# A change to a kernel

A Trainium2 kernel in raw Bass. Each change is traced through the code before it is run; then its result is given, and at the end why.

## The inputs

From the reference program:

~~~python
D_MODEL = 1024
BATCH = 1
SEQ = 256
DEPTH = 1
N_MEM = 256
EPS = 1e-6
FOX_HEADS = 8
FOX_HEAD_DIM = 64
FOX_WIDTH = FOX_HEADS * FOX_HEAD_DIM
Q_BLOCK = 128
GDN_HEADS = 4
GDN_HEAD_DIM = 128
GDN_WIDTH = GDN_HEADS * GDN_HEAD_DIM
CONV_WIDTH = 4
CHUNK = 64
MIX_WIDTH = FOX_WIDTH + GDN_WIDTH
IN_PROJ_SIZES = (FOX_WIDTH, FOX_WIDTH, FOX_WIDTH, FOX_HEADS,
                 GDN_WIDTH, GDN_WIDTH, GDN_WIDTH, GDN_WIDTH, GDN_HEADS, GDN_HEADS)
IN_PROJ_WIDTH = sum(IN_PROJ_SIZES)
SPLIT_POINTS = tuple(np.cumsum(IN_PROJ_SIZES)[:-1].tolist())
MEM_HEADS = 4
MEM_HEAD_DIM = D_MODEL // MEM_HEADS
D_FF = 2816
FFN_RESIDUAL_WEIGHT = 0.5
CONV_WIDTH_2 = D_MODEL
CONV_TAPS = 31
DIFF_HEADS = 8
DIFF_HEAD_DIM = 64
DIFF_V_DIM = 2 * DIFF_HEAD_DIM
QK_WIDTH = DIFF_HEADS * 2 * DIFF_HEAD_DIM
ATTN_WIDTH = DIFF_HEADS * DIFF_V_DIM
ROPE_THETA = 500000.0
ROPE_DIM = DIFF_HEAD_DIM // 4
IN_SIZES = (CONV_WIDTH_2, CONV_WIDTH_2, QK_WIDTH, QK_WIDTH, ATTN_WIDTH, D_MODEL, D_MODEL)
def setup_inputs(seed=0):
    out = dict(first_inputs(seed))
    for name, value in second_inputs(seed + 1).items():
        if name != "x":
            out[name + "_2"] = value
    return out
def setup_inputs(seed=0):
    import zlib
    import numpy as np
    out = dict(_drawn_inputs(seed))
    spreads = {}
    factors = {'ffn1_post_norm': 3.338,
     'gdn_out_norm': 3.304,
     'mix_post_norm': 2.901,
     'mem_pre_norm': 3.858,
     'mem_kv_norm': 2.733,
     'mem_post_norm': 3.343,
     'ffn2_pre_norm': 4.346,
     'ffn2_post_norm': 6.842,
     'norm1_g_2': 6.874,
     'conv_dw_b_2': 64.0,
     'conv_ln_g_2': 43.695,
     'conv_ln_b_2': 64.0,
     'b_pw2_2': 64.0,
     'q_norm_g_2': 8.0,
     'k_norm_g_2': 8.0,
     'lambda_q1_2': 64.0,
     'lambda_k1_2': 64.0,
     'lambda_q2_2': 8.0,
     'lambda_k2_2': 8.0,
     'subln_g_2': 39.775,
     'norm2_g_2': 6.784,
     'router_bias_2': 8.0}
    for name, (base, spread) in spreads.items():
        noise = np.random.default_rng([zlib.crc32(name.encode()), seed]).standard_normal(out[name].shape)
        drawn = base * np.exp(spread * noise) if base else spread * noise
        out[name] = __import__('jax').numpy.asarray(drawn.astype(out[name].dtype))
    for name, factor in factors.items():
        out[name] = (out[name] * factor).astype(out[name].dtype)
    return out
~~~

## The kernel

This version passes the check below. Parts that the changes do not touch are left out, as marked.

~~~python
from contextlib import ExitStack
import math
import numpy as np
import concourse.bass as bass
from concourse import mybir
F32 = mybir.dt.float32
F32R = mybir.dt.float32r
I32 = mybir.dt.int32
ALU = mybir.AluOpType
ACT = mybir.ActivationFunctionType
AX = mybir.AxisListType
P = 128
D = 1024
DC = D // P
S = 256
T = S // P
# ... lines 17 to 20 left out
N_EXP = 64
NS = 4
# ... lines 23 to 28 left out
ARENA = 16448
class Steps:
    def __init__(self, eng, own):
        self.eng, self.own, self.count = eng, own, {}
    def __call__(self, ins, sem=None):
        sem = self.own if sem is None else sem
# ... lines 35 to 39 left out
        self.eng, self.full, self.free, self.n = eng, full, free, 0
    def fill(self):
        if self.n >= 8:
            self.eng.wait_ge(self.free, self.n - 7)
        self.n += 1
        return (self.n - 1) % 8
    def take(self):
        self.n += 1
        self.eng.wait_ge(self.full, self.n)
        return (self.n - 1) % 8
# ... lines 50 to 54 left out
        self.eng, self.full, self.free, self.banks, self.n = eng, full, free, banks, 0
    def fill(self):
        if self.n >= len(self.banks):
            self.eng.wait_ge(self.free, self.n - len(self.banks) + 1)
        self.n += 1
        return self.banks[(self.n - 1) % len(self.banks)]
    def take(self):
        self.n += 1
        self.eng.wait_ge(self.full, self.n)
        return self.banks[(self.n - 1) % len(self.banks)]
# ... lines 65 to 79 left out
def program(nc, A, out, ctx):
    sems = {}
    def sem(name):
        if name not in sems:
            sems[name] = ctx.enter_context(nc.semaphore(name))
        return sems[name]
    def sb(name, shape, dt=F32):
        return ctx.enter_context(nc.sbuf_tensor(name, shape, dt))
    ring = [sb(f"ring{i}", [P, SLOT]) for i in range(NS)]
    wide = [r[:, 0:DC * 512].rearrange("p (c n) -> p c n", c=DC) for r in ring]
    down = [r[:, DC * 512:SLOT].rearrange("p (f n) -> p f n", f=2) for r in ring]
    h = sb("h", [P, T, D])
    xn = sb("xn", [P, T, D])
    xT = sb("xT", [P, DC, S])
    ident = sb("ident", [P, P])
# ... lines 95 to 108 left out
    arena = sb("arena", [P, ARENA])
    ps = [ctx.enter_context(nc.psum_tensor(f"bank{i}", [P, 512], F32)) for i in range(8)]
# ... lines 111 to 118 left out
    def carve(start, *shape):
        end = start + int(np.prod(shape))
        assert end <= ARENA, (start, shape)
        return view(arena, start, shape), end
    def every(ap, *shape):
        for _ in shape:
# ... lines 125 to 129 left out
    psum_full, psum_free = sem("psum_full"), sem("psum_free")
# ... lines 131 to 141 left out
    release = []
    handed = []
    passed = []
    class Pe:
# ... lines 146 to 149 left out
        def slot(self):
            b = self.block
            self.block += 1
            self.eng.wait_ge(loaded[b % NS], 16 * LOADS * (b // NS + 1))
            return b % NS
# ... lines 155 to 157 left out
        def leave_out(self, n):
            self.q.n += n
            self.eng.sem_inc(psum_full, n)
        def released(self):
            release.append((psum_full, self.q.n))
    class Vec:
# ... lines 164 to 183 left out
        def taken_back(self):
            self.eng.wait_ge(psum_free, self.do.count[psum_free.name])
        def give_back(self, n):
            self.eng.sem_inc(psum_free, n)
# ... lines 188 to 196 left out
    class Act:
# ... lines 198 to 207 left out
        def take(self):
            b, full = passed[self.own]
            self.own += 1
            self.eng.wait_ge(psum_full, full)
            return b
        def taken(self):
            self.eng.wait_ge(psum_free, passed[self.own - 1][1])
# ... lines 215 to 220 left out
        def full(self, hand):
            self.eng.wait_ge(psum_full, hand[1])
# ... lines 223 to 285 left out
    def vec_to_features_shared(v, dst, chunks, gain=None, shift=None):
        for c in range(0, chunks, 2):
# ... lines 288 to 300 left out
            ins.then_inc(psum_free, 1)
            v.do.count[psum_free.name] += 1
        v.taken_back()
    def act_to_features(a, dst, chunks, gain=None, shift=None):
        for c in range(2, chunks, 4):
            b = a.take()
            if gain is None:
                a.eng.activation(dst[:, c:c + 2, :], view(ps[b], 0, (2, S)), ACT.Copy)\
                 .then_inc(psum_free, 1)
            else:
# ... lines 311 to 316 left out
                ins.then_inc(psum_free, 1)
    def pe_tiles_to_features(pe, src, chunks):
        banks = [pe.q.fill() for _ in range(0, chunks, 2)]
        full = pe.q.n
        for t in range(T):
            pe.get()
            for c in range(chunks):
                ins = pe.eng.transpose(ps[banks[c // 2]][:, c % 2 * S + t * P:c % 2 * S + (t + 1) * P],
                                       src(c, t), ident[:])
                if t == T - 1 and c % 2:
                    ins.then_inc(psum_full, 1)
    def pe_to_features(pe, src, chunks):
        for c in range(0, chunks, 2):
# ... lines 330 to 334 left out
            ins.then_inc(psum_full, 1)
# ... lines 336 to 338 left out
    def pe_tokens(pe, lhs, n=512, bias=None):
        w = wide[pe.slot()]
        for t in range(T):
# ... lines 342 to 347 left out
            ins.then_inc(psum_full, 1)
        pe.released()
    def pe_features(pe, rhs):
        w = wide[pe.slot()]
        for f in range(0, 4, 2):
# ... lines 353 to 358 left out
            ins.then_inc(psum_full, 1)
        pe.released()
    def pe_product(pe, lhs):
        for _ in range(2):
# ... lines 363 to 381 left out
    class Sp:
        def __init__(self, eng):
            self.eng, self.block = eng, 0
        def load(self, parts):
            b = self.block
            self.block += 1
            if b >= NS:
                self.eng.wait_ge(*release[b - NS])
            pairs = parts(b % NS)
# ... lines 391 to 420 left out
    def ff_sems(tag):
        return [sem(f"{tag}_{x}") for x in ("gu_full", "silu_set", "hidden_set", "down_done")]
    def ff_weight_sems(tag):
        return [[sem(f"{tag}_{x}{p}") for p in range(3)] for x in ("high_set", "low_set")]
# ... lines 425 to 448 left out
    def pe_ff(pe, tag, n):
        gu_full, _, hidden_set, down_done = ff_sems(tag)
        _, low_set = ff_weight_sems(tag)
# ... lines 452 to 501 left out
    def act_ff(ac, tag, n, base):
        gu_full, silu_set, hidden_set, down_done = ff_sems(tag)
        high_set, _ = ff_weight_sems(tag)
# ... lines 505 to 528 left out
    def vec_ff(v, tag, n, base):
        _, silu_set, hidden_set, down_done = ff_sems(tag)
# ... lines 531 to 624 left out
    SHIFT1, SCALE1, GATE1, SHIFT2, SCALE2, GATE2 = range(6)
    GROUPS4 = 4
    group_heads = sb("group_heads", [P, 1])
# ... lines 628 to 637 left out
    def pe_mod_parts(pe, full, fill):
        for n in range(2):
            w = wide[pe.slot()]
            b = fill()
            for c in range(DC):
                k = c % GROUPS4
                ins = pe.eng.matmul(ps[b][32 * k:32 * (k + 1), :],
                                    cT[:, c:c + 1].to_broadcast([P, 32]), w[:, c, :],
                                    start=c < GROUPS4, stop=c >= DC - GROUPS4)
            ins.then_inc(full, 1)
            yield
    def pe_mods(pe, which):
        pe.eng.wait_ge(c_set, 1)
        for _ in which:
            for _ in pe_mod_parts(pe, mod_full, pe.mods.fill):
                release.append((mod_full, pe.mods.n))
        pe.eng.wait_ge(mod_free, pe.mods.n)
    def act_mods(a):
        def one(k):
            def evict():
                b = a.mods.take()
                a.do(a.eng.activation(mod_parts[:, k // 2, k % 2 * 512:k % 2 * 512 + 512],
                                      ps[b][:], ACT.Copy), mod_free)
            return evict
# ... lines 662 to 681 left out
        v.do(v.eng.scalar_tensor_tensor(s_, s_, 1.0, ada_gain[:, block], ALU.add, ALU.mult))
    def sp_mod(sp, which):
        for n in range(2):
# ... lines 685 to 690 stand in the diff
    GH, GD, CH = 4, 128, 64
    PAD = 3
# ... lines 693 to 699 left out
    def bank_pairs(t, heads):
        banks = bank_heads(t, heads)
        return list(zip(banks[::2], banks[1::2]))
    def mixer():
# ... lines 704 to 746 left out
        ACT_BANKS, VEC_BANKS = (0, 1, 2, 3), (4, 5, 6, 7)
        act_full, act_free = sem("mixer_act_full"), sem("mixer_act_free")
# ... lines 749 to 792 left out
        def pe_part(pe):
# ... lines 794 to 798 left out
            to_act = Banks(pe.eng, act_full, act_free, ACT_BANKS)
            to_vec = Banks(pe.eng, vec_full, vec_free, VEC_BANKS)
            def features(w, f):
# ... lines 802 to 806 left out
                ins.then_inc(act_full, 1)
                if f:
                    release.append((act_full, to_act.n))
            def tokens(w, t):
                b = to_act.fill()
                for c in range(DC):
                    ins = mm(ps[b][:], xT[:, c, t * P:(t + 1) * P], w[:, c, :], start=c == 0,
                             stop=c == DC - 1)
                ins.then_inc(act_full, 1)
                if t:
                    release.append((act_full, to_act.n))
# ... lines 818 to 839 left out
            def scores(t):
                kw = (t + 1) * P
                for pair in bank_pairs(t, FH):
                    banks = [to_vec.fill() for _ in pair]
                    for k, both in enumerate(zip(*pair)):
                        for b, hd in zip(banks, both):
                            r = slice(FD * (hd % 2), FD * (hd % 2 + 1))
                            mm(ps[b][:, k * kw:(k + 1) * kw], fqT[r, hd // 2, t * P:(t + 1) * P],
                               fkT[r, hd // 2, 0:kw], start=True, stop=False)
                        for b, hd in zip(banks, both):
                            r0 = FD * (hd % 2)
                            ins = mm(ps[b][:, k * kw:(k + 1) * kw],
                                     ident[r0:r0 + FH, r0 + hd:r0 + hd + 1].to_broadcast([FH, P]),
                                     nF[hd % 2][:, 0:kw], start=False, stop=True)
                            if hd in (pair[0][-1], pair[1][-1]):
                                ins.then_inc(vec_full, 1)
            def soft_to_keys(t, i):
                def go():
# ... lines 858 to 862 left out
                    ins.then_inc(act_full, 1)
# ... lines 864 to 875 left out
            def fox_to_features(i):
                def go():
# ... lines 878 to 884 left out
                    ins.then_inc(act_full, 1)
# ... lines 886 to 1031 left out
            def product(half):
                for n in range(2):
                    for t in range(T):
# ... lines 1035 to 1038 left out
                        if half:
                            ins.then_inc(psum_full, 1)
# ... lines 1041 to 1054 left out
        def vec_part(v):
# ... lines 1056 to 1064 left out
            def convolve(pair):
                wait(padded_set, pair + 1)
# ... lines 1067 to 1242 left out
        def act_part(a):
# ... lines 1244 to 1253 left out
            def evict(dst, src, how=ACT.Copy, **more):
                do(f(dst, src, how, **more), act_free)
# ... lines 1256 to 1295 left out
            def fox_exps(t):
                wait(max_set, t + 1)
                for hd in range(FH):
                    do(f(tiles[t][:, hd, :], tiles[t][:, hd, :], ACT.Exp,
                         bias=mx[:, t, hd:hd + 1], accum_out=den[:, t, hd:hd + 1]))
                a.eng.sem_inc(exps_set, 1)
            for t in range(T):
                b = mine.take()
                evict(gz[:, t, :], ps[b][:], ACT.Silu)
                a.eng.sem_inc(gz_set, 1)
                fox_exps(t)
            for t in range(T):
                for i in range(0, FH * (t + 1), 4):
                    b = mine.take()
                    evict(softT[t][:, i:i + 4, :], view(ps[b], 0, (4, P)))
# ... lines 1311 to 1313 left out
            for i in range(2):
                b = mine.take()
                evict(xT[:, 2 * i:2 * i + 2, :], view(ps[b], 0, (2, S)))
                a.eng.sem_inc(fox_features, 1)
            wait(squares_set, OF_O)
            do(f(oss, oss, ACT.Sqrt, bias=eps[:], scale=1.0 / GD))
            a.eng.sem_inc(roots_set, 1)
            act_product_norm(a)
        def sp_part(sp):
            ff = by_feature("w_in", FF0, FH)
            gba = by_feature("w_in", GB0, 8)
            sp.load(lambda s: [(wide[s][:, :, 0:8], ff), (wide[s][:, 0:4, 8:16], gba[:, 0:4, :]),
                               (wide[s][:, 4:8, 8:16], gba[:, 4:8, :])])
            for lo in (GQ0, GQ0 + 512, GQ0 + 1024, 0, FK0, FV0, GZ0):
                sp.project("w_in", lo)
            MEM["sp_rows"](sp)
            for lo in (0, 512):
                sp.project("w_out", lo, natural=True)
        return (pe_part, vec_part, act_part, sp_part), pool_part
# ... lines 1333 to 1339 stand in the diff
        val, e = carve(e, T, D)
        qT, e = carve(e, DC, S)
# ... lines 1342 to 1345 left out
        def mem_rows():
            flat = ring[mem_block[0] % NS][:]
            return view(flat, 0, (T, D)), view(flat, T * D, (T, D))
        mem_set, mem_ready = sem("mem_set"), sem("mem_scales_set")
        SQUARES, NORMED, FEATURES = 1, 2, 3
        def pe_transposes(pe, to):
            left = list(range(0, DC, 2))
            def bank():
                if not mem_block:
                    mem_block.append(pe.block)
                    pe.slot()
# ... lines 1357 to 1360 left out
                for k in range(2):
                    for t in range(T):
                        ins = pe.eng.transpose(ps[b][:, k * S + t * P:k * S + (t + 1) * P],
                                               src(c + k, t), ident[:])
                ins.then_inc(to.full, 1)
                if not left:
                    release.append((to.full, to.n))
# ... lines 1368 to 1396 left out
        def sp_rows(sp):
            src = A["mem"].rearrange("b (t p) d -> p (b t) d", p=P)
            sp.load(lambda s: [(view(ring[s][:], 0, (T, D))[:, t, a:b], src[:, t, a:b])
                               for t, a, b in ((0, 0, D), (1, 0, 512), (1, 512, D))])
        def pe_part(pe):
            mm, tr = pe.eng.matmul, pe.eng.transpose
            pe.eng.wait_ge(mem_set, FEATURES)
            for _ in range(2):
                pe_features(pe, memT)
            pe_tokens(pe, memT)
            pe_tiles_to_features(pe, strided(xn), DC)
            w = wide[pe.slot()]
            mine = len(release)
            release.append(None)
            def last_values(t):
# ... lines 1412 to 1415 left out
                ins.then_inc(psum_full, 1)
            last_values(0)
            pe.get()
            for _ in range(2):
                pe_features(pe, xT)
            pe.get()
            for t in range(T):
                for hd in range(0, MH, 2):
# ... lines 1424 to 1427 left out
                            ins = mm(ps[b][:, k * S:(k + 1) * S], qT[:, at, t * P:(t + 1) * P],
                                     kT[:, at, :], start=c == 0, stop=c == HC - 1)
# ... lines 1430 to 1435 stand in the diff
                    b = pe.q.fill()
                    for k in range(2):
                        for m in range(T):
                            n = k * T + m
# ... lines 1440 to 1445 stand in the diff
                for k in range(2):
                    for m in range(T):
# ... lines 1448 to 1450 left out
                ins.then_inc(psum_full, 1)
            pe.get()
            pe.leave_out(LEFT_OUT)
            pe_product(pe, oT)
        def vec_part(v):
            e, do = v.eng, v.do
            vec_norm(v, h)
            def take(dst, n):
                for c in range(0, DC, 2):
                    b = v.q.take()
                    do(e.tensor_copy(dst[:, c:c + 2, :], view(ps[b], 0, (2, S))), psum_free)
            take(kT, 4)
            def values(t, n):
                b = v.q.take()
                do(e.tensor_copy(val[:, t, n * 512:(n + 1) * 512], ps[b][:]), psum_free)
            values(0, 0)
            values(1, 0)
            vec_to_features(v, xT, DC, preg[:, 2])
# ... lines 1469 to 1471 left out
            scale = (MH / D) ** 0.5
            for t in range(T):
                for hd in range(0, MH, 2):
                    b = v.q.take()
                    do(e.tensor_scalar(soft[:, t, hd:hd + 2, :], view(ps[b], 0, (2, S)), scale,
                                       None, ALU.mult), psum_free)
# ... lines 1478 to 1480 left out
            for t in range(T):
                v.answer()
                do(e.reciprocal(den[:, t], den[:, t]))
                do(e.tensor_tensor(soft[:, t], soft[:, t], along(den[:, t], S), ALU.mult))
# ... lines 1485 to 1490 stand in the diff
                    do(e.tensor_copy(
# ... lines 1492 to 1497 stand in the diff
            v.ask()
            cut_ahead["vec"](v)
            vec_product_residual(v)
        def act_part(a):
            act_norm(a, h)
            a.get()
            for t in range(T):
                for hd in range(MH):
                    a.do(a.eng.activation(soft[:, t, hd, :], soft[:, t, hd, :], ACT.Exp,
                                          bias=mx[:, t, hd:hd + 1],
# ... lines 1508 to 1512 left out
        def sp_part(sp):
            for lo in (0, 512):
                sp.project("mem_w_kv", lo)
            for lo in (1024, 1536):
# ... lines 1517 to 1530 stand in the diff
    def vec_gated_product(v, bank, gate, banks_done):
        def gated(t, n):
            at = slice(n * 512, (n + 1) * 512)
            v.do(v.eng.tensor_tensor(xn[:, t, at], bank(t, n)[:], gate[:, at], ALU.mult))
# ... lines 1535 to 1537 left out
        for t in range(T):
            v.eng.wait_ge(banks_done, 2 + t)
            gated(t, 1)
            v.do(v.eng.tensor_tensor(h[:, t], h[:, t], xn[:, t], ALU.add))
            v.ask()
    def hybrid():
        TAPS, MAPS, HD, HEADS = 31, 16, 64, 8
# ... lines 1545 to 1548 left out
        qk, e = carve(e, 2 * T, MAPS, HD)
        val, e = carve(e, T, D)
# ... lines 1551 to 1553 left out
        assert e <= BIAS0
        kT0 = qk_T0 + HEADS * S
        sq = view(arena, kT0, (T, MAPS, HD))
        rot_a, rot_b = (view(arena, kT0 + i * 512, (2 * T, MAPS, 8)) for i in range(2))
        tap_rows = arena[0:TAPS + 3, qk0 + 2048:qk0 + 2048 + D]
        tiles = [view(arena, 0, (MAPS, P)), view(arena, qk0, (MAPS, S))]
        softT = xT[:].rearrange("p c s -> p (c s)").rearrange("p (b q) -> p b q", q=P)
        y_attn = view(arena, qk_T0, (T, D))
# ... lines 1562 to 1568 stand in the diff
        act_full, act_free = sem("hybrid_act_full"), sem("hybrid_act_free")
        vec_full, vec_free = sem("hybrid_vec_full"), sem("hybrid_vec_free")
        ACT_BANKS, VEC_BANKS = (0, 1, 2, 3), (4, 5, 6, 7)
        sig_set, conv_ready, qk_set = sem("conv_gate_set"), sem("conv_ready"), sem("qk_set")
        qk_ready, convT_set = sem("qk_normed"), sem("convT_set")
# ... lines 1574 to 1581 stand in the diff
        f32s = lambda lo, *shape: view(sm, DC * ROWS + lo, shape)
        ss, mx, den = f32s(0, 2 * T, MAPS), f32s(64, T, MAPS), f32s(96, T, MAPS)
        ang, trig, turns = f32s(128, 2, T, 8), f32s(160, 2, T, 8), f32s(192, 2, T, 8)
# ... lines 1585 to 1587 left out
        params_E = sb("hybrid_params", [P, 8 * HD + 8])
# ... lines 1589 to 1592 left out
        pos_i = sb("positions", [P, T], I32)
        params.extend([(qg, A["q_norm_g_2"][0].partition_broadcast(P)),
                       (kg, A["k_norm_g_2"][0].partition_broadcast(P)),
                       (sub_g, A["subln_g_2"][0].partition_broadcast(P)),
                       (pos_i[:], A["positions_2"][0].rearrange("(t p) -> p t", p=P))])
        params.extend((lams[:, i * HD:(i + 1) * HD], A[n][0].partition_broadcast(P))
                      for i, n in enumerate(("lambda_q1_2", "lambda_k1_2", "lambda_q2_2",
                                             "lambda_k2_2")))
        taps_loaded = sem("tap_rows_loaded")
        conv_step = sem("conv_step")
        THETA, ROT = 500000.0, 16
# ... lines 1604 to 1613 stand in the diff
        def pe_part(pe):
            mm, tr = pe.eng.matmul, pe.eng.transpose
            assert pe.q.n % 8 == 4, pe.q.n
            pe_tiles_to_features(pe, strided(xn), DC)
# ... lines 1618 to 1620 left out
            to_act = Banks(pe.eng, act_full, act_free, ACT_BANKS)
            to_vec = Banks(pe.eng, vec_full, vec_free, VEC_BANKS)
            def features(to):
                w = wide[pe.slot()]
                for f in range(0, 4, 2):
                    b = to.fill()
                    for k in range(2):
                        for c in range(DC):
                            ins = mm(ps[b][:, k * S:(k + 1) * S],
                                     w[:, c, (f + k) * P:(f + k + 1) * P], xT[:, c, :],
                                     start=c == 0, stop=c == DC - 1)
                    ins.then_inc(to.full, 1)
                release.append((to.full, to.n))
            def tokens(to, w, lhs, t, bias=None):
                b = to.fill()
                for c in range(DC):
                    ins = mm(ps[b][:], lhs[:, c, t * P:(t + 1) * P], w[:, c, :], start=c == 0,
                             stop=c == DC - 1 and bias is None)
                if bias is not None:
                    ins = mm(ps[b][:], bias[0], bias[1], start=False, stop=True)
                ins.then_inc(to.full, 1)
            def projected(to):
                w = wide[pe.slot()]
                for t in range(T):
                    tokens(to, w, xT, t)
                release.append((to.full, to.n))
            def conv_to_tokens(half):
                wait(conv_ready, half + 1)
                for t in range(T):
                    b = to_act.fill()
                    for k in range(4):
                        ins = tr(ps[b][:, k * P:(k + 1) * P],
                                 acc[:, 4 * half + k, t * P:(t + 1) * P], ident[:])
                    ins.then_inc(act_full, 1)
            def to_features(to, src):
                for c in range(0, DC, 2):
                    b = to.fill()
                    for k in range(2):
                        for t in range(T):
                            ins = tr(ps[b][:, k * S + t * P:k * S + (t + 1) * P],
                                     src(t)[:, (c + k) * P:(c + k + 1) * P], ident[:])
                    ins.then_inc(to.full, 1)
            def scores(t, pairs=slice(0, 4)):
                kw = (t + 1) * P
                for pair in bank_pairs(t, MAPS)[pairs]:
                    banks = [to_vec.fill() for _ in pair]
                    for k, maps in enumerate(zip(*pair)):
                        for b, m in zip(banks, maps):
                            r = slice(HD * (m % 2), HD * (m % 2 + 1))
                            ins = mm(ps[b][:, k * kw:(k + 1) * kw],
                                     qT[r, m // 2, t * P:(t + 1) * P], kT[r, m // 2, 0:kw],
                                     start=True, stop=True)
                            if m in (pair[0][-1], pair[1][-1]):
                                ins.then_inc(vec_full, 1)
            def soft_to_keys(t):
                wait(soft_set, t + 1)
                blocks = [(hd, k) for hd in range(HEADS) for k in range(t + 1)]
                for i in range(0, len(blocks), 4):
                    b = to_vec.fill()
                    for n, (hd, k) in enumerate(blocks[i:i + 4]):
                        ins = tr(ps[b][:, n * P:(n + 1) * P],
                                 tiles[t][:, 2 * hd, k * P:(k + 1) * P], ident[:])
# ... lines 1683 to 1693 left out
            def y_features(t):
                wait(y_set, t + 1)
                src = y_attn[:, t].rearrange("p (q c) -> p c q", c=DC)
                for c0, to in ((0, to_vec), (4, to_act)):
                    b = to.fill()
                    for k in range(4):
                        ins = tr(ps[b][:, k * P:(k + 1) * P], src[:, c0 + k, :], ident[:])
                    ins.then_inc(to.full, 1)
            features(to_vec)
            features(to_act)
            wait(taps_loaded, 64)
            b = to_vec.fill()
            for c in range(DC):
                ins = tr(ps[b][:, c * ROWS:(c + 1) * ROWS], tap_rows[:, c * P:(c + 1) * P],
                         ident[0:ROWS, 0:ROWS])
            ins.then_inc(vec_full, 1)
            features(to_vec)
            features(to_act)
            for _ in range(4):
                projected(to_act)
            conv_to_tokens(0)
            for _ in range(2):
                projected(to_act)
            conv_to_tokens(1)
            for _ in range(2):
                projected(to_act)
            wait(qk_ready, 1)
            to_features(to_vec, lambda t: qk[:, t].rearrange("p m d -> p (m d)"))
            to_features(to_act, lambda t: qk[:, T + t].rearrange("p m d -> p (m d)"))
            wait(ln_ready, 1)
            to_features(to_act, lambda t: convT[:, t])
# ... lines 1725 to 1750 stand in the diff
            tokens(to_vec, w[1], acc, 0, bias[1])
            soft_to_keys(1)
            tokens(to_vec, w[0], acc, 1, bias[0])
            release.append((vec_full, to_vec.n))
            values(1)
            y_features(0)
            tokens(to_vec, w[1], acc, 1, bias[1])
            release.append((vec_full, to_vec.n))
            w = [wide[pe.slot()] for _ in range(2)]
            for t in range(T):
                wait(y_vec, t + 1)
                wait(y_act, t + 1)
                for n in range(2):
                    tokens(to_vec, w[n], xT, t)
                    if t:
                        release.append((vec_full, to_vec.n))
# ... lines 1767 to 1769 left out
            to_act.emptied()
            ring_left.append((vec_free, to_vec.n))
        def vec_part(v):
# ... lines 1773 to 1776 left out
            vec_to_features_shared(v, xT, DC, modT[:, 0], modT[:, 1])
# ... lines 1778 to 1848 left out
            for i in range(2 * T):
                x = qk[:, i]
                do(tt(x, x, along(ss[:, i], HD), ALU.mult))
                do(tt(x, x, every(qg if i < T else kg, MAPS), ALU.mult))
                sin, cos = (every(trig[:, j, i % T], MAPS) for j in range(2))
# ... lines 1854 to 1863 left out
            for t in range(T):
                do(ts(convT[:, t], convT[:, t], mean[:, t:t + 1], var[:, t:t + 1], ALU.add,
                      ALU.mult))
            e.sem_inc(ln_ready, 1)
# ... lines 1868 to 1872 left out
            for t in range(T):
                for maps in bank_heads(t, MAPS):
                    b = mine.take()
                    dst = tiles[t][:, maps[0]:maps[-1] + 1:2, :]
                    got = view(ps[b], 0, (len(maps), (t + 1) * P))
                    if t:
                        do(cp(dst[:, :, 0:P], got[:, :, 0:P]))
                    do(tt(dst[:, :, t * P:], got[:, :, t * P:], every(causal[:], len(maps)),
                          ALU.add), vec_free)
                do(e.tensor_reduce(mx[:, t], tiles[t], AX.X, ALU.max))
                do(ts(mx[:, t], mx[:, t], -HD ** -0.5, None, ALU.mult))
                v.ask()
            def weigh(t):
                kw = (t + 1) * P
# ... lines 1887 to 1897 left out
            def attended(t):
                for c in range(0, D, 512):
# ... lines 1900 to 1905 left out
            def sub_norm(t):
# ... lines 1907 to 1911 left out
                wait(gate_set, 1)
                do(tt(y_attn[:, t], y_attn[:, t], gate_attn[:, t], ALU.mult))
            def conv_part(t, n):
                at = slice(n * 512, (n + 1) * 512)
# ... lines 1916 to 1942 left out
            wait(gate1_set, 2)
# ... lines 1944 to 1957 left out
        def act_part(a):
# ... lines 1959 to 1967 left out
            def evict(dst, src, how=ACT.Copy, **more):
                do(f(dst, src, how, **more), act_free)
# ... lines 1970 to 1980 left out
            def conv_tokens(half):
                for t in range(T):
                    b = mine.take()
                    evict(convT[:, t, half * 512:(half + 1) * 512], ps[b][:],
                          accum_out=sums[:, t, half:half + 1])
                    a.eng.sem_inc(convT_set, 1)
            def value_columns(n):
                for t in range(T):
                    b = mine.take()
                    evict(val[:, t, n * 512:(n + 1) * 512], ps[b][:])
            def gates(dst, n):
                for t in range(T):
                    b = mine.take()
                    evict(dst[:, t, n * 512:(n + 1) * 512], ps[b][:], ACT.Sigmoid)
# ... lines 1995 to 1997 left out
            do(f(ss, ss, ACT.Sqrt, bias=eps[:], scale=1.0 / HD))
# ... lines 1999 to 2002 left out
            for t in range(T):
                do(f(gate_scratch[:], convT[:, t], ACT.Square, bias=mean[:, t:t + 1],
                     accum_out=var[:, t:t + 1]))
            do(f(var, var, ACT.Sqrt, bias=eps[:], scale=1.0 / D))
            a.put()
            gates(gate_conv, 0)
            gates(gate_conv, 1)
            a.eng.dma_start(hybrid_gates[0], gate_conv).then_inc(gate_stored, 16)
            for c in range(0, HEADS, 2):
                b = mine.take()
                evict(kT[:, c:c + 2, :], view(ps[b], 0, (2, S)))
            a.eng.sem_inc(kT_set, 1)
            for c in range(0, DC, 2):
                b = mine.take()
                for k in range(2):
                    do(f(acc[:, c + k, :], ps[b][:, k * S:(k + 1) * S], ACT.Silu,
# ... lines 2019 to 2028 stand in the diff
                    do(f(tiles[t][:, m, :], tiles[t][:, m, :], ACT.Exp, scale=HD ** -0.5,
# ... lines 2030 to 2041 stand in the diff
            wait(gate_stored, 16)
            a.eng.dma_start(gate_conv, hybrid_gates[0]).then_inc(gate_back, 16)
            a.get()
            do(f(oss[:, 0], oss[:, 0], ACT.Sqrt, bias=eps[:], scale=1.0 / P))
            a.put()
            a.get()
            do(f(oss[:, 1], oss[:, 1], ACT.Sqrt, bias=eps[:], scale=1.0 / P))
            a.put()
            for t in range(T):
                b = mine.take()
                evict(xT[:, 4:8, t * P:(t + 1) * P], view(ps[b], 0, (4, P)))
                a.eng.sem_inc(y_act, 1)
        gate_scratch = view(arena, kT0 + 1024, (D,))
# ... lines 2055 to 2061 stand in the diff
                sp.project("w_pw2_2", lo, natural=True)
            for lo in (0, 512):
                sp.project("w_out_2", lo)
# ... lines 2065 to 2067 left out
    def experts():
# ... lines 2069 to 2073 left out
        def rounded(name, start, *shape):
            n = int(np.prod(shape))
            assert start + n <= ARENA
# ... lines 2077 to 2101 left out
        gates, e = carve(e, T, N_EXP)
        scores, e = carve(e, T, N_EXP)
# ... lines 2104 to 2129 left out
        word = sb("step_word", [1, STEPS])
        packed = [x[:].rearrange("p a b -> p (a b)").rearrange("p (c n) -> p c n", c=DC)
                  for x in (xn, xT)]
# ... lines 2133 to 2157 left out
            return (base[0] + 1 + k) % NS
        def pool_part(eng, g, load_bias):
            if not load_bias:
# ... lines 2161 to 2169 stand in the diff
               .then_inc(router_loaded, 16)
        def pe_part(pe):
            mm, tr, wait = pe.eng.matmul, pe.eng.transpose, pe.eng.wait_ge
            for _ in pe_mod_parts(pe, psum_full, pe.q.fill):
                pe.released()
            for left_by in ring_left:
                wait(*left_by)
            pe_tiles_to_features(pe, strided(xn), DC)
# ... lines 2178 to 2180 left out
            for t in range(T):
                for c in range(DC):
                    ins = mm(ps[b][:, t * N_EXP:(t + 1) * N_EXP], xT[:, c, t * P:(t + 1) * P],
                             router[:, c, :], start=c == 0, stop=c == DC - 1)
            mm(ps[b][:, 128:256], ones, tri, start=True, stop=True)
            ins = mm(ps[b][:, 256:258], tri, ones[:, 0:2], start=True, stop=True)
            ins.then_inc(psum_full, 1)
# ... lines 2188 to 2194 stand in the diff
            pe.q.emptied()
            base.append(pe.block)
            s = pe.slot()
            def shared_gu(f, k):
                for c in range(DC):
                    at = slice((2 * k + f) * P, (2 * k + f + 1) * P)
                    ins = mm(ps[4 + f][:, k * S:(k + 1) * S], wide[s][:, c, at], xT[:, c, :],
# ... lines 2202 to 2478 left out
        def act_part(a):
            f, do, wait = a.eng.activation, a.do, a.eng.wait_ge
            act_norm(a, h)
            for n in range(2):
                do(f(parts_F[:, n, :], ps[a.take()][:], ACT.Copy), gate2_parts_set)
                a.eng.sem_inc(psum_free, 1)
# ... lines 2485 to 2491 left out
            for n in range(2):
                f(gate2[:, n * 512:(n + 1) * 512], ps[a.take()][:], ACT.Copy).then_inc(psum_free, 1)
# ... lines 2494 to 2516 left out
        def sp_part(sp):
            sp_mod(sp, GATE2)
            wait = sp.eng.wait_ge
# ... lines 2520 to 2541 left out
            for g, x in enumerate(here):
                wait(*release[base[0] + 1 + g - NS])
# ... lines 2544 to 2566 left out
    def _(eng):
        pe = Pe(eng)
        eng.wait_ge(consts, 1)
        for i, (pe_part, _, _, _) in enumerate(stages):
# ... lines 2571 to 2575 left out
    def _(eng):
# ... lines 2577 to 2579 left out
        for i, (_, vec_part, _, _) in enumerate(stages):
# ... lines 2581 to 2585 left out
    def _(eng):
# ... lines 2587 to 2590 left out
        for i, (_, _, act_part, _) in enumerate(stages):
# ... lines 2592 to 2601 left out
    def _(eng):
# ... lines 2603 to 2656 left out
    def _(eng):
        sp = Sp(eng)
        eng.dma_start(h[:], A["x"].rearrange("b (t p) d -> p (b t) d", p=P)).then_inc(x_loaded, 16)
        for _, _, _, sp_part in stages:
# ... lines 2661 to 2674 left out
~~~

## The check

Each version is built for the chip and then run in the instruction-level simulator with its race detector on. The run must end, and the outputs must be finite and agree with the reference within bounds. A version can fail by a data race, a semaphore race, a deadlock, NaN or inf, wrong values, a read of memory that it has not written, or a refusal by the build. The simulator fills memory that was never written with NaN and refuses most reads of bytes that still belong to an earlier tile. The race detector takes semaphore waits and drains, with what follows from them, as order. Queue order serves between TensorE's matmuls and transposes, except in the row-tile case below; on another engine it does not order a compute instruction's write after an earlier compute instruction's read, whatever the distance. It also counts as data races, when nothing orders them, two engines on one PSUM bank and 32-partition quadrant, reads included; two matmuls from different row tiles of one tiling mode into one bank and quadrant; and two Pool instructions in which different Q7 cores both read or both write the same 16 partitions, the cores being counted from each operand's start partition. A wait on an engine's compute instruction covers its earlier compute instructions. Most reads of SBUF or PSUM bytes last written under another tensor's name are refused, padding included.

## Change 1, to the kernel above

~~~diff
--- before.py
+++ after.py
@@ -685,6 +685,9 @@
             sp.project("w_ada_2", which * D + n * 512)
     gain_order = [n for s, n in zip("ABCD", (
         "ffn1_post_norm", "mix_post_norm", "mem_post_norm", "ffn2_post_norm")) if s in STAGES]
+    BIAS0 = ARENA - D
+    bias_rows, _ = carve(BIAS0, D)
+    gate1_rows = sb("gate1_row_heads", [P, 1])
     STAGE_PARTS = {"A": dense("ffn1", 0, True, SCALE1, SHIFT1),
                    "D": dense("ffn2", 4, False, SCALE2, SHIFT2)}
     FH, FD = 8, 64
@@ -1333,7 +1336,7 @@
     STAGE_PARTS["B"], pool_B = mixer()
     def memory():
         MH, HC = 4, 2
-        LEFT_OUT = 4
+        LEFT_OUT = 2
         memT = view(ring[1][:, DC * 512:SLOT], 0, (DC, S))
         oT, e = carve(0, DC, S)
         kT, e = carve(e, DC, S)
@@ -1430,6 +1433,9 @@
                     ins.then_inc(psum_full, 1)
             last_values(1)
             release[mine] = (psum_full, pe.q.n)
+            gate_parts = pe_mod_parts(pe, psum_full, pe.q.fill)
+            next(gate_parts)
+            pe.released()
             for t in range(T):
                 pe.get()
                 for hd in range(0, MH, 2):
@@ -1440,6 +1446,8 @@
                             ins = tr(ps[b][:, n * P:(n + 1) * P],
                                      soft[:, t, hd + k, m * P:(m + 1) * P], ident[:])
                     ins.then_inc(psum_full, 1)
+            next(gate_parts)
+            pe.released()
             pe.get()
             for c in range(0, DC, 2):
                 b = pe.q.fill()
@@ -1485,6 +1493,10 @@
                 v.feed()
                 if t == 0:
                     values(1, 1)
+            def gate1_part(n):
+                b = v.q.take()
+                do(e.tensor_copy(bias_rows[:, n * 512:(n + 1) * 512], ps[b][:]), psum_free)
+            gate1_part(0)
             for t in range(T):
                 for hd in range(0, MH, 2):
                     b = v.q.take()
@@ -1492,6 +1504,7 @@
                         softT[:, hd:hd + 2, :, t * P:(t + 1) * P].rearrange(
                             "p h m q -> p (h m) q"), view(ps[b], 0, (4, P))), psum_free)
             v.feed()
+            gate1_part(1)
             take(oT, 4)
             v.leave_out(LEFT_OUT)
             v.feed()
@@ -1517,14 +1530,13 @@
                 sp.project("mem_w_kv", lo)
             for lo in (0, 512):
                 sp.project("mem_w_q", lo)
+            sp_mod(sp, GATE1)
             for lo in (0, 512):
                 sp.project("mem_w_o", lo, natural=True)
         ahead = dict(pe_transposes=pe_transposes, vec_scale=vec_scale, act_squares=act_squares,
                      act_scale=act_scale, act_features=act_features, sp_rows=sp_rows)
         return (pe_part, vec_part, act_part, sp_part), ahead
     STAGE_PARTS["C"], MEM = memory()
-    BIAS0 = ARENA - D
-    bias_rows, _ = carve(BIAS0, D)
     bias_loaded = sem("bias_rows_loaded")
     arena_free = sem("stage_E_left_arena")
     ring_left = []
@@ -1562,7 +1574,6 @@
         gate_attn = view(arena, kT0, (T, D))
         gate_conv = view(arena, 0, (T, D))
         gate1 = gainb[0][:]
-        gate_parts = xn[:, 0].rearrange("p (n k) -> p n k", n=2)
         scratch = [xn[:, 1], view(arena, qk0, (D,))]
         gate_stored, gate_back = sem("hybrid_gate_stored"), sem("hybrid_gate_back")
         convT = xn
@@ -1574,8 +1585,7 @@
         ln_ready, silu_set = sem("convT_normed"), sem("conv_silu_set")
         qT_set, kT_set = sem("qT_set"), sem("kT_set")
         soft_set, softT_set = sem("soft_set"), sem("softT_set")
-        parts_set, gate1_set, gate_set = sem("gate1_parts_set"), sem("gate1_set"), \
-            sem("gate_attn_set")
+        gate1_set, gate_set = sem("gate1_set"), sem("gate_attn_set")
         y_set, y_vec, y_act = sem("y_set"), sem("y_features_vec"), sem("y_features_act")
         ROWS = TAPS + 3
         taps = view(sm, 0, (DC, ROWS))
@@ -1604,10 +1614,11 @@
         def pool_part(eng, g, gains_before):
             if gains_before:
                 eng.wait_ge(gain_used, gains_before)
-            g(eng.memset(bias_rows, 0.0))
-            eng.dma_start(bias_rows[0:6], A["b_ada_2"].rearrange("l (j n) -> (l j) n", j=6))\
+            g(eng.tensor_tensor(gate1_rows[:], group_heads[:], ident[:, GATE1 + 1:GATE1 + 2],
+                                ALU.add))
+            eng.dma_start(bias_rows[1:7], A["b_ada_2"].rearrange("l (j n) -> (l j) n", j=6))\
                .then_inc(bias_loaded, 16)
-            eng.dma_start(bias_rows[6:7], A["b_pw2_2"]).then_inc(bias_loaded, 16)
+            eng.dma_start(bias_rows[7:8], A["b_pw2_2"]).then_inc(bias_loaded, 16)
             eng.dma_start(tap_rows[0:TAPS], A["conv_dw_2"][0]).then_inc(taps_loaded, 16)
             for i, name in enumerate(("conv_dw_b_2", "conv_ln_g_2", "conv_ln_b_2")):
                 eng.dma_start(tap_rows[TAPS + i:TAPS + i + 1], A[name]).then_inc(taps_loaded, 16)
@@ -1725,26 +1736,22 @@
             wait(qT_set, 1)
             wait(kT_set, 1)
             scores(0)
-            for _ in pe_mod_parts(pe, act_full, to_act.fill):
-                release.append((act_full, to_act.n))
             w = wide[pe.slot()]
             for t in range(T):
+                tokens(to_act, w, xT, t)
                 scores(1, slice(2 * t, 2 * t + 2))
-                tokens(to_act, w, xT, t)
             release.append((act_full, to_act.n))
-            wait(parts_set, 2)
             wait(bias_loaded, 32)
             for n in range(2):
                 b = to_act.fill()
-                mm(ps[b][:], ident[:, GATE1:GATE1 + 1].to_broadcast([P, P]),
-                   bias_rows[:, n * 512:(n + 1) * 512], start=True, stop=False)
-                mm(ps[b][:], group_heads[:].to_broadcast([P, P]), gate_parts[:, n, :],
-                   start=False, stop=True).then_inc(act_full, 1)
+                mm(ps[b][:], gate1_rows[:].to_broadcast([P, P]),
+                   bias_rows[:, n * 512:(n + 1) * 512], start=True, stop=True)\
+                    .then_inc(act_full, 1)
             projected(to_act)
             soft_to_keys(0)
             wait(silu_set, 1)
             w = [wide[pe.slot()] for _ in range(2)]
-            bias = [(ident[:, 6:7].to_broadcast([P, P]), bias_rows[:, n * 512:(n + 1) * 512])
+            bias = [(ident[:, 7:8].to_broadcast([P, P]), bias_rows[:, n * 512:(n + 1) * 512])
                     for n in range(2)]
             tokens(to_vec, w[0], acc, 0, bias[0])
             values(0)
@@ -2019,10 +2026,6 @@
                          bias=ln_b[:, c + k:c + k + 1], scale=ln_g[:, c + k:c + k + 1]),
                        act_free if k else None)
             a.eng.sem_inc(silu_set, 1)
-            for n in range(2):
-                b = mine.take()
-                evict(gate_parts[:, n, :], ps[b][:])
-                a.eng.sem_inc(parts_set, 1)
             def exps(t):
                 a.get()
                 for m in range(MAPS):
@@ -2030,12 +2033,12 @@
                          bias=mx[:, t, m:m + 1], accum_out=den[:, t, m:m + 1]))
                 a.put()
             exps(0)
-            exps(1)
             gates(gate_attn, 0)
             for n in range(2):
                 b = mine.take()
                 evict(gate1[:, n * 512:(n + 1) * 512], ps[b][:])
                 a.eng.sem_inc(gate1_set, 1)
+            exps(1)
             gates(gate_attn, 1)
             a.eng.sem_inc(gate_set, 1)
             a.get()
@@ -2055,7 +2058,6 @@
         def sp_part(sp):
             for lo in (0, D, 512, D + 512, *range(2 * D, 6 * D, 512)):
                 sp.project("w_in_2", lo)
-            sp_mod(sp, GATE1)
             for lo in range(6 * D, 7 * D, 512):
                 sp.project("w_in_2", lo)
             for lo in (0, 512):
@@ -2161,9 +2163,9 @@
                 eng.wait_ge(arena_free, 1)
             if load_bias:
                 g(eng.memset(bias_rows, 0.0))
-                eng.dma_start(bias_rows[0:6], A["b_ada_2"].rearrange("l (j n) -> (l j) n", j=6))\
+                eng.dma_start(bias_rows[1:7], A["b_ada_2"].rearrange("l (j n) -> (l j) n", j=6))\
                    .then_inc(bias_loaded, 16)
-                eng.dma_start(bias_rows[6:7], A["b_pw2_2"]).then_inc(bias_loaded, 16)
+                eng.dma_start(bias_rows[7:8], A["b_pw2_2"]).then_inc(bias_loaded, 16)
             eng.dma_start(router, weight("w_router_2").rearrange("(p c) n -> p c n", c=DC))\
                .then_inc(router_loaded, 16)
             eng.dma_start(bias64, A["router_bias_2"][0].partition_broadcast(P))\
@@ -2188,7 +2190,7 @@
             for n in range(2):
                 wait(gate2_parts_set, n + 1)
                 b = pe.q.fill()
-                mm(ps[b][:], ident[:, GATE2:GATE2 + 1].to_broadcast([P, P]),
+                mm(ps[b][:], ident[:, GATE2 + 1:GATE2 + 2].to_broadcast([P, P]),
                    bias_rows[:, n * 512:(n + 1) * 512], start=True, stop=False)
                 mm(ps[b][:], group_heads[:].to_broadcast([P, P]), parts_F[:, n, :], start=False,
                    stop=True).then_inc(psum_full, 1)
~~~

### Trace

1. The hunks in order.
 - `BIAS0`, `bias_rows` (arena 15424..16447) move up; `gate1_rows` [P, 1] is new.
 - `LEFT_OUT` goes from 4 to 2.
 - The memory PE part runs `gate_parts` in two `next` calls, each with one fill and one release.
 - The memory vector part gains `gate1_part(0)` and `gate1_part(1)`, copying a bank into `bias_rows`.
 - `sp_mod(sp, GATE1)` moves from `hybrid` to `memory`.
 - `gate_parts` (in `xn`) and `parts_set` go away.
 - The Pool part of `hybrid` drops a memset, adds a `tensor_tensor` into `gate1_rows`, and loads bias rows at 1:7 and 7:8.
 - In the PE part of `hybrid`, `tokens(to_act, w, xT, t)` now precedes `scores(1, ...)`; gate1 is one matmul per half; the selector is column 7.
 - The scalar part of `hybrid` loses two evictions, and `exps(1)` moves below `gates(gate_attn, 0)` and gate1.
 - The experts' rows and selector shift by one.

2. Does the bank count still close? Two fills are added and two fewer are left out, so `pe.q.n` after memory is unchanged and `assert pe.q.n % 8 == 4` keeps its value. The PE order is `last_values(1)`, gate half 0, four transpose banks, gate half 1, then oT. The vector order is `values(1, 1)`, `gate1_part(0)`, four softT copies, `gate1_part(1)`, `take(oT, 4)`. The two agree.

3. Do the weight slots match? The load order is four `mem_w_kv` blocks, two `mem_w_q`, two GATE1, two `mem_w_o`. PE takes two features, one tokens, the held `w`, two features, two gate slots, then the product. Each `next` stops at `yield` after its increment, and `pe.released()` records that count. `release[mine]` was reserved earlier, so list order equals block order. A fill waits only for the take eight fills earlier: gate half 0 follows four q banks, four score banks and one value bank, so it waits for the second q bank. There is no cycle.

4. Are the numbers right? GATE1 is 2 and GATE2 is 5. `pe_mod_parts` writes every partition of each bank: quadrant k holds the sum over c % 4 == k, repeated 32 times. The copy therefore leaves all 128 rows finite. The DMAs then put ada row j on row j + 1 and `b_pw2_2` on row 7. Assuming `group_heads` holds ones at 0, 32, 64 and 96, which its use with group partials implies, adding `ident[:, 3:4]` selects row 3, ada row 2. Row 0 stays a partial. Column 7 selects `b_pw2_2`, and `GATE2 + 1` = 6 selects ada row 5. The values agree.

5. Who orders `bias_rows` and `gate1_rows`? The Pool DMAs follow `eng.wait_ge(gain_used, gains_before)`, as the arena load of `tap_rows` does. The body of `g` is left out, but the old memset followed by a DMA over its rows needed completion there. PE reads after `wait(bias_loaded, 32)`, and both DMAs are queued after the `tensor_tensor`. The Pool operands are SBUF at partition 0, so they are legal. Whether stage D uses the arena tail is in lines left out.

6. Do the scalar banks of `hybrid` still pair up? After the Silu banks PE fills gate t = 0, gate t = 1, gate1 n = 0, gate1 n = 1, then `projected`. The scalar engine takes `gates(gate_attn, 0)` twice, gate1 twice, then `gates(gate_attn, 1)`. The order agrees.

7. What did the removed order cover? `gate_attn = view(arena, kT0, (T, D))` is 2048 elements at `kT0`. The definition of `kT` is not printed, but `kT0 = qk_T0 + HEADS * S` lies one `HEADS * S` block after the q block, and the evictions `kT[:, c:c + 2, :]` with `view(ps[b], 0, (2, S))` give it shape (8, 256), also 2048. By name and size `kT` is those same elements. `scores(1)` reads `kT[r, m // 2, 0:kw]` with `kw` = 256. Formerly the scalar engine ran `exps(1)` before the gates. Its `a.get()` waits for the vector `v.ask()` of t = 1, which follows the vector's takes of all eight `scores(1)` banks, so every read of `kT` was finished before `gate_attn` was written.

8. Does anything replace that wait? First trip, t = 0: PE issues `tokens(to_act, w, xT, 0)`, whose last matmul increments `act_full`, then `scores(1, slice(0, 2))`. The scalar engine has done `exps(0)`, whose get is met by the vector's ask for t = 0. It takes that bank and evicts to `dst[:, 0, 0:512]`, which is `kT` heads 0 and 1. The first pairs of `scores(1)` cover maps from 0 up, so heads 0 and 1 are read by matmuls queued after the increment the scalar engine waited for.

9. Last trip, t = 1: `tokens` for t = 1 increments `act_full`, and `scores(1, slice(2, 4))` comes after it. The eviction writes `gate_attn[:, 1, 0:512]`, elements 1024..1535, heads 4 and 5. At t = 1 there are 16 maps of 256 columns, two per 512-column bank, hence eight banks and four pairs of two heads each; pairs 2 and 3 read heads 4 to 7. The overlap recurs.

10. Could bank pressure order them? `scores` fills `to_vec`, banks 4 to 7; the tokens use `to_act`, banks 0 to 3, with separate semaphores. The scalar wait on `act_full` covers only PE work up to the tokens matmul, and the later matmuls are exactly the readers. The ask for t = 0 precedes the vector's t = 1 takes, so `exps(0)` covers none of them. The Trainium skill says the engines run independently and meet only through semaphores. No wait stands between these writes and reads.

11. Do the later gates add to it? `gates(gate_attn, 1)` now follows `exps(1)`, whose get covers all of `scores(1)`. Gate1 goes to `gainb[0]`, away from `kT`. Only `gates(gate_attn, 0)` is exposed.

12. Weighing: the memory half, bank counts and row selection hold. The moved `exps(1)` drops the only wait between PE reads of `kT` and scalar writes of `gate_attn`, and the swapped `tokens` line puts the writer's trigger ahead of the readers. The pair is unordered on every schedule; wrong scores could follow, but the detector should name the race first. The unprinted placement of `kT` is the main doubt. The forecast is a data race in SBUF.

Verdict before the run: it fails with a data race (chance of passing: 7 in 100).

### Result

The version failed with a data race.

~~~text
RaceCondition: Single-core race (core 0)
WRITE(arena) without proper synchronization with prior op READ(arena) which is PE instruction #4028, but this WRITE is only synchronized with PE instructions through #4027.
Prior Instruction I-3631 :  PE Matmult wait:S[hybrid_vec_free]>=11 out=[dt.float32@bank5_set:[[512, 128], [1, 256]]] in=[dt.float32@arena_set+12528:[[16448, 64], [1, 256]], dt.float32@arena_set+10608:[[16448, 64], [1, 128]]] start_tensor_calc=True stop_tensor_calc=True tile_size=(64, 128) tile_position=(0, 0) 
Current Instruction I-11007 : ACT Activation wait:S[hybrid_act_full]>=33 out=[dt.float32@arena_set+12528:[[16448, 128], [1, 512]]] in=[dt.float32@bank0_set:[[512, 128], [1, 512]], 0, 1, 0] func=ActivationFunctionType.Sigmoid  update:S[hybrid_act_free]++1
Prior Instruction Traceback:
  File 
~~~

## Trying a fix

Step 8 found it: ACT I-11007 writes gate half 0 at arena+12528 after `hybrid_act_full` reaches 33, covering PE through #4027. I-3631, PE #4028, reads `kT` head 0 there into bank5. Putting `tokens` after its `scores` slice supplies order and keeps `exps(1)` moved.

~~~diff
--- before.py
+++ after.py
@@ -1739,6 +1739,6 @@
             w = wide[pe.slot()]
             for t in range(T):
+                scores(1, slice(2 * t, 2 * t + 2))
                 tokens(to_act, w, xT, t)
-                scores(1, slice(2 * t, 2 * t + 2))
             release.append((act_full, to_act.n))
             wait(bias_loaded, 32)
~~~

At t = 0 the increment follows reads of heads 0 to 3 and the eviction overwrites heads 0 and 1; at t = 1 it follows every read, before heads 4 and 5 are overwritten. Bank and release counts stay, and the vector engine can drain `to_vec` without this gate, so no cycle appears. A second fault may hide in the early `bias_rows` writes or the Pool `tensor_tensor`, whose ordering rests on left-out lines. A pass is likely. Chance of passing: 87 in 100.

The patched version passed the check.

The run confirms that queueing each `scores(1, ...)` slice before its `tokens` line cures the fault in this check; the patched version was not run on a chip. Which heads a slice reads rests on the left-out `bank_heads`. The patch gives up the change's swap, and with it issuing those tokens ahead of the scores, but keeps the later `exps(1)`. Moving `exps(1)` back above `gates(gate_attn, 0)` is another place, which was not run.

## Why change 1 failed

The deciding rule, from the check: a wait on the increment of a PE compute instruction covers that instruction and the earlier compute ones, so by itself it leaves readers queued later unordered. Before the change two things protected `kT`: each scores half stood before its tokens, and `exps(1)` stood before the gates. A chip is exposed too: the Trainium skill's architecture page calls unsynchronised concurrent access a real hazard. No corrupted scores were shown in this run.

The trace in hindsight. Steps 7 and 8 decided it. Step 12 is false in "drops the only wait between PE reads of `kT` and scalar writes": the kernel before the change also issued `scores(1, slice(0, 2))` before the t = 0 tokens, and all halves before the t = 1 tokens, so the `act_full` wait by itself covered the K reads of the bytes that each eviction writes. Both protections had to go, and the patched version passed with only the first restored.

The doubt over `kT` is settled: both accesses start at arena+12528. Steps 5 and 7 rested on left-out bodies of `g`, `get` and `ask`. Step 4 guessed the contents of `group_heads`; the patched version keeps the `gate1_rows` matmul unchanged and its values passed.

To carry over. When a write reuses the bytes of an operand and either the reader's issue order or the writer's place moves, find the PE compute instruction whose increment the writer waits for, and check that every read of those bytes is issued before it or covered by another wait.
